# A change to a kernel

A Trainium2 kernel in Tile. Each change is traced through the code before it is run; then its result is given, and at the end why.

## The inputs

From the reference program:

~~~python
D_MODEL = 1024
BATCH = 1
SEQ = 256
DEPTH = 2
HEAD_DIM = 64
MOBA_HEADS = 8
SB_HEADS = 8
MOBA_WIDTH = MOBA_HEADS * HEAD_DIM
SB_WIDTH = SB_HEADS * HEAD_DIM
ATTN_IN = 3 * (MOBA_WIDTH + SB_WIDTH)
ATTN_OUT = MOBA_WIDTH + SB_WIDTH
MOBA_BLOCK = 256
MOBA_TOPK = 3
MOBA_Q_CHUNK = 32
SB_Q_BLOCK = 128
ROPE_THETA = 500000.0
ROPE_DIMS = HEAD_DIM // 4
GDN_HEADS = 8
GDN_HEAD_DIM = 128
GDN_WIDTH = GDN_HEADS * GDN_HEAD_DIM
GDN_IN = 4 * GDN_WIDTH + 2 * GDN_HEADS
GDN_CONV = 4
GDN_CHUNK = 64
FFN_HIDDEN = -(-8 * D_MODEL // (3 * 256)) * 256
N_EVEN = (DEPTH + 1) // 2
N_ODD = DEPTH // 2
EPS = 1e-6
CTX_LEN = 256
GRID_W = 64
D_FF = 2816
N_MOD = 9
D_MIX = 1024
F_GROUPS = 4
F_GROUP_DIM = 64
F_W = F_GROUPS * F_GROUP_DIM
CONV_HEADS = 4
CONV_HEAD_DIM = 64
CONV_W = CONV_HEADS * CONV_HEAD_DIM
CONV_K = 3
MLA_HEADS = 8
QK_NOPE = 64
QK_ROPE = 32
V_DIM = 64
Q_LORA = 384
KV_LORA = 256
MLA_OUT = MLA_HEADS * V_DIM
ROPE_BASE = 10000.0
AXIS_ROPE = QK_ROPE // 2
Q_BLOCK = 128
def setup_inputs(seed=0):
    out = dict(first_inputs(seed))
    for name, value in second_inputs(seed + 1).items():
        if name != "x":
            out[name + "_2"] = value
    return out
def setup_inputs(seed=0):
    import zlib
    import numpy as np
    out = dict(_drawn_inputs(seed))
    spreads = {}
    factors = {'norm_mix_g': 2.749,
     'gdn_norm_g': 4.95,
     'ctx_2': 3.817,
     'ffn1_norm_2': 8.0,
     'mix_norm_2': 5.676,
     'q_norm_2': 38.927,
     'kv_norm_2': 41.057,
     'ffn2_norm_2': 42.153,
     'final_norm_2': 8.129}
    for name, (base, spread) in spreads.items():
        noise = np.random.default_rng([zlib.crc32(name.encode()), seed]).standard_normal(out[name].shape)
        drawn = base * np.exp(spread * noise) if base else spread * noise
        out[name] = jnp.asarray(drawn.astype(out[name].dtype))
    for name, factor in factors.items():
        out[name] = (out[name] * factor).astype(out[name].dtype)
    return out
~~~

## The kernel

This version passes the check below. Parts that the changes do not touch are left out, as marked.

~~~python
import math
from contextlib import ExitStack
import numpy as np
import concourse.bass as bass
import concourse.tile as tile
from concourse import mybir
F32 = mybir.dt.float32
F32R = mybir.dt.float32r
I32 = mybir.dt.int32
AF = mybir.ActivationFunctionType
OP = mybir.AluOpType
AX = mybir.AxisListType
T = 256
D = 1024
KT = D // 128
FT = 2816 // 128
EPS = 1e-6
MODS_IN, MODS_OUT = 6, 10
THIRDS = [(0, 8), (8, 15), (15, 22)]
UNIT = 1024
NEG = -1.0e30
LOG_SET = "natural_log_exp_and_others"
SILU_SET = "silu_and_others"
ATTN_SCALE = 96.0 ** -0.5
def _mods(name, l, ch):
    return [("mod", (name, l, ch, kt), [(name, l, kt * 128, ch * 1024, 1024)]) for kt in range(KT)]
def _cols(key, name, l, c0, w=128, kts=KT):
    return ("mat", key, [(name, l, kt * 128, c0, w) for kt in range(kts)])
def _rows(key, name, l, m, k0, k1):
    return ("mat", key, [(name, l, k * 128, m * 128, 128) for k in range(k0, k1)])
def _spread(units, mods, every):
    out, mods = mods[:3], mods[3:]
    for i, u in enumerate(units):
        out.append(u)
        if i % every == every - 1 and mods:
            out.append(mods.pop(0))
    return out + mods
def _evenly(units, mods, a, b):
    n = len(units) - a - b
    out, k = [], 0
    for i, u in enumerate(units):
        out.append(u)
        while k < len(mods) and i >= a + k * n // len(mods):
            out.append(mods[k])
            k += 1
    return out
def _ffn_units(key, win, wout, l):
    u = []
    for t, (j0, j1) in enumerate(THIRDS):
        for j in range(j0, j1):
            u.append(_cols((key, "g", j), win, l, j * 128))
            u.append(_cols((key, "u", j), win, l, 2816 + j * 128))
        for m in range(KT):
            u.append(_rows((key, "o", t, m), wout, l, m, j0, j1))
    return u
# ... lines 56 to 69 left out
def plan():
    def A(l, *chs):
        return sum([_mods("ada_w", l, c) for c in chs], [])
    def B(l, *chs):
        return sum([_mods("w_mod_2", l, c) for c in chs], [])
# ... lines 75 to 98 left out
    u += _evenly(_ffn_units(("f", 1), "ffn_w_in", "ffn_w_out", 1), B(0, 1, 2), MODS_IN, MODS_OUT)
    u += _evenly(_ffn_units(("f1", 0), "ffn1_w_in_2", "ffn1_w_out_2", 0), B(0, 3, 4, 5, 6, 7), MODS_IN, MODS_OUT)
    u += _spread(_mix_units(0), B(0, 8), 2)
    u += _evenly(_ffn_units(("f2", 0), "ffn2_w_in_2", "ffn2_w_out_2", 0), B(1, 0, 1, 2, 3), MODS_IN, MODS_OUT)
    u += _evenly(_ffn_units(("f1", 1), "ffn1_w_in_2", "ffn1_w_out_2", 1), B(1, 4, 5, 6, 7), MODS_IN, MODS_OUT)
    u += _spread(_mix_units(1), B(1, 8), 2)
    u += _ffn_units(("f2", 1), "ffn2_w_in_2", "ffn2_w_out_2", 1)
    return u
PLAN = plan()
WIDTH = [sum(b[4] for b in x[2]) for x in PLAN]
OFFS = np.concatenate([[0], np.cumsum([w * 128 for w in WIDTH])]).tolist()
WTOTAL = OFFS[-1]
def pack_weights(inp):
# ... lines 112 to 117 left out
    arr["w_kr"] = np.tile(inp["w_in_2"][:, :, 1664:1696], (1, 1, 4))
# ... lines 119 to 128 left out
    for (kind, key, blocks), w, o in zip(PLAN, WIDTH, OFFS):
        v = out[o:o + 128 * w].reshape(128, w)
        c = 0
        for name, l, r0, c0, cw in blocks:
            a = arr[name] if l is None else arr[name][l]
            v[:, c:c + cw] = a[r0:r0 + 128, c0:c0 + cw]
            c += cw
    return out
def _vec(v):
    return np.ascontiguousarray(v.reshape(-1, 128).T)
COLS = {}
def _col_plan():
    o = 0
    for name, n in (("norm_mix_g", 16), ("norm_ffn_g", 16), ("ada_b", 96), ("final_norm_g", 8),
                    ("gdn_conv", 96), ("gdn_norm_g", 1), ("a_log", 1), ("dt", 1), ("c", 8),
                    ("b_mod_2", 144), ("ffn1_norm_2", 16), ("mix_norm_2", 16), ("ffn2_norm_2", 16),
                    ("final_norm_2", 8), ("conv_w_2", 12), ("q_norm_2", 6), ("kv_norm_2", 4),
                    ("c_2", 8), ("c_ctx_2", 8), ("inv_freq", 1)):
        COLS[name] = (o, n)
        o += n
    return o
NCOL = _col_plan()
def pack_cols(i):
    def pad(v):
        p = np.zeros((128, 1), np.float32)
        p[:v.size, 0] = v
        return p
    def lay(v):
        return np.concatenate([_vec(v[l]) for l in range(v.shape[0])], axis=1)
# ... lines 158 to 162 left out
    parts = {
        "norm_mix_g": lay(i["norm_mix_g"]), "norm_ffn_g": lay(i["norm_ffn_g"]), "ada_b": lay(i["ada_b"]),
        "final_norm_g": _vec(i["final_norm_g"]), "gdn_conv": conv1, "gdn_norm_g": _vec(i["gdn_norm_g"][0]),
        "a_log": pad(i["gdn_a_log"][0]), "dt": pad(i["gdn_dt_bias"][0]), "c": _vec(i["c"][0]),
        "b_mod_2": lay(i["b_mod_2"]), "ffn1_norm_2": lay(i["ffn1_norm_2"]), "mix_norm_2": lay(i["mix_norm_2"]),
        "ffn2_norm_2": lay(i["ffn2_norm_2"]), "final_norm_2": _vec(i["final_norm_2"]), "conv_w_2": conv2,
        "q_norm_2": lay(i["q_norm_2"]), "kv_norm_2": lay(i["kv_norm_2"]), "c_2": _vec(i["c_2"][0]),
# ... lines 170 to 172 left out
def constants():
# ... lines 174 to 188 left out
    st = np.where(p[:, None] < p[None, :], 0.0, NEG)
# ... lines 190 to 219 left out
    for g in range(2):
        s = slice(64 * g, 64 * g + 64)
        dd[s, 64 * g:64 * g + 64] = np.cos(ad) / 128.0
        dd[s, 128 + 64 * g:128 + 64 * g + 64] = np.sin(ad) / 128.0
# ... lines 224 to 229 left out
    c["rope2"] = np.concatenate([np.tile(np.cos(ang), (4, 1)), np.tile(np.sin(ang), (4, 1))], 1)
    return {k: np.ascontiguousarray(v.astype(np.float32)) for k, v in c.items()}
CONST = constants()
CONST_GROUPS = (("ident", "ones", "triu"),
# ... lines 234 to 236 left out
    def __init__(self, hi, lo):
        self.hi, self.lo = hi, lo
PHASES = {
    "attn": {"h": (512, 8), "qz": (512, 6), "v": (512, 4), "u": (256, 4), "og": (512, 8), "pz": (768, 3),
             "sm": (512, 2), "e": (768, 1), "pt": (768, 1), "tab": (512, 1), "t": (256, 2)},
    "ffn1": {"h": (512, 8), "t": (256, 4), "s": (256, 3), "hid": (512, 11), "macc": (1024, 2)},
    "ffn2": {"h": (512, 16), "t": (256, 4), "s": (512, 2), "hid": (512, 18), "macc": (1024, 2)},
    "gdn": {"h": (512, 8), "t": (256, 2), "qk": (512, 5), "v": (256, 5), "at": (384, 4), "lt": (384, 4),
            "vb": (256, 4), "dec": (384, 2), "kb": (256, 1), "m": (512, 2), "dt": (512, 3), "d": (512, 2),
            "y": (512, 2), "uu": (512, 2), "os": (512, 4), "ga": (256, 3)},
    "mix": {"h": (512, 18), "t": (256, 2), "raw": (512, 6), "tmp": (512, 4), "o": (512, 8), "p": (512, 2),
            "pt": (512, 2), "ru": (256, 1)},
}
LEAD = 2
TAIL = 3
class Builder:
    RAW, RAWM, SPL = 6, 3, 5
    LOOK, LOOKS = 12, 3
    def __init__(self, tc, es, a):
        self.tc, self.nc, self.a = tc, tc.nc, a
        def pool(name, bufs=1, **k):
            return es.enter_context(tc.tile_pool(name=name, bufs=bufs, **k))
        self.cp = pool("const")
        self.xp = pool("x")
        self.rp = pool("raw", self.RAW)
        self.rm = pool("rawm", self.RAWM)
        self.sp = pool("spl", self.SPL)
        self.np_ = pool("norm")
        self.sm = pool("small", 4)
        self.pp = pool("psum", space=bass.MemoryType.PSUM)
        self.pos = self.pd = self.ps = 0
        self.raw, self.spl = {}, {}
        self.mod = {}
        self.unsettled = None
        self.nt = 0
        self.pes = None
    def phase(self, name):
        if self.pes is not None:
            self.pes.close()
        self.pes = ExitStack()
        if name:
            self.tags = PHASES[name]
            self.wp = self.pes.enter_context(self.tc.tile_pool(name=name, bufs=1, reuse_waits="tile"))
    def t(self, tag, n=None, dt=F32):
        self.nt += 1
        c, b = self.tags[tag]
        return self.wp.tile([128, n or c], dt, name=f"{tag}_{self.nt}", tag=tag, bufs=b)
    def col(self, n):
        self.nt += 1
        return self.sm.tile([128, n], F32, name=f"s{self.nt}", tag="s")
    def keep(self, n, name):
        return self.cp.tile([128, n], F32, name=name)
    def nrm(self, tag, n, bufs):
        self.nt += 1
        return self.np_.tile([128, n], F32, name=f"{tag}_{self.nt}", tag=tag, bufs=bufs)
    def psum(self, tag, bufs):
        self.nt += 1
        return self.pp.tile([128, 512], F32, name=f"p{tag}_{self.nt}", tag=tag, bufs=bufs)
    def mm(self):
        return self.psum("mm", 3)
    def ax(self):
        return self.psum("ax", 3)
    def pump(self):
        nc = self.nc
        while self.pd < min(len(PLAN), self.pos + self.LOOK):
            kind, n, i = PLAN[self.pd][0], WIDTH[self.pd], self.pd
            p, tag = (self.rm, "rawm") if kind == "mod" else (self.rp, "raw")
            t = p.tile([128, UNIT], F32, name=f"r{i}", tag=tag)
            nc.sync.dma_start(t[:, :n], self.a["w"][OFFS[i]:OFFS[i] + 128 * n].rearrange("(p c) -> p c", p=128))
            self.raw[i] = t
            self.pd += 1
        ahead, i = 0, self.pos
        while i < self.pd and ahead < self.LOOKS:
            if PLAN[i][0] == "mat":
                ahead += 1
                if i >= self.ps:
                    n = WIDTH[i]
                    r = self.raw.pop(i)
                    h = self.sp.tile([128, UNIT], F32R, name=f"h{i}", tag="wh")
                    lo = self.sp.tile([128, UNIT], F32R, name=f"l{i}", tag="wl")
                    nc.scalar.copy(h[:, :n], r[:, :n])
                    nc.vector.tensor_tensor(lo[:, :n], r[:, :n], h[:, :n].bitcast(F32), op=OP.subtract)
                    self.spl[i] = Unit(h, lo)
                    self.ps = i + 1
            i += 1
    def get(self, key):
        self.flush()
        i = self.pos
        assert PLAN[i][1] == key, (PLAN[i][1], key)
        self.pump()
        self.pos += 1
        return self.spl.pop(i)
    def flush(self):
        while self.pos < len(PLAN) and PLAN[self.pos][0] == "mod":
            self.pump()
            r = self.raw.pop(self.pos)
            self.mod_unit(PLAN[self.pos][1], r)
            self.pos += 1
    def mm3(self, out, u, j, ah, al, start, stop, w=128):
        nc = self.nc
        wh, wl = u.hi[:, j * w:j * w + w], u.lo[:, j * w:j * w + w]
        nc.tensor.matmul(out, wh, ah, start=start, stop=False)
        nc.tensor.matmul(out, wh, al, start=False, stop=False)
        nc.tensor.matmul(out, wl, ah, start=False, stop=stop)
    def mmt(self, out, ah, al, u, j, start, stop, w=512):
        nc = self.nc
        wh, wl = u.hi[:, j * w:j * w + w], u.lo[:, j * w:j * w + w]
        nc.tensor.matmul(out, ah, wh, start=start, stop=False)
        nc.tensor.matmul(out, ah, wl, start=False, stop=False)
        nc.tensor.matmul(out, al, wh, start=False, stop=stop)
    def gemm(self, u, h, c0, c1, p=None):
        p = self.mm()[:, :c1 - c0] if p is None else p
        k = len(h)
        for j, (ah, al) in enumerate(h):
            self.mm3(p, u, j, ah[:, c0:c1], al[:, c0:c1], j == 0, j == k - 1)
        return p
    def lead(self, units, h, c0, c1):
        ps = [(self.ax if i % 2 else self.mm)()[:, :c1 - c0] for i in range(len(units))]
        k = len(h)
        for j, (ah, al) in enumerate(h):
            for u, p in zip(units, ps):
                self.mm3(p, u, j, ah[:, c0:c1], al[:, c0:c1], j == 0, j == k - 1)
        return ps
    def pair(self, tag, n):
        if n <= T:
            t = self.t(tag, 512, F32R)
            return t[:, :n], t[:, T:T + n]
        return self.t(tag, 512, F32R)[:, :n], self.t(tag, 512, F32R)[:, :n]
    def split(self, src, hi, lo):
        self.nc.scalar.copy(hi, src)
        self.nc.vector.tensor_tensor(lo, src, hi.bitcast(F32), op=OP.subtract)
        return hi, lo
    def log_set(self):
        self.tc.keep_in_program_order(self.nc.scalar.preload_act_table_set(LOG_SET))
    def mod_unit(self, key, r):
        self.settle()
        name, l, ch, kt = key
        s0, ns = (0, 1) if name == "ada_w" else (1, 2)
        if kt == 0:
            self.acc_mod = "macc" in self.tags
            if self.acc_mod:
                self.macc = [self.t("macc") for _ in range(ns)]
            else:
                self.pmod = self.psum("md", 1)
        if not self.acc_mod:
            self.mod_rows(self.pmod, self.cond[:, kt, :], r, kt == 0, kt == KT - 1)
            if kt == KT - 1:
                self.mod_end(key, self.pmod)
            return
        for s, a in enumerate(self.macc):
            e = self.mod_engine(s, kt)
            w = self.cond[:, kt, s0 + s:s0 + s + 1]
            if kt == 0:
                e.tensor_scalar(a, r, w, None, op0=OP.mult)
            else:
                e.scalar_tensor_tensor(a, r, w, a, op0=OP.mult, op1=OP.add)
        if kt == KT - 1:
            self.unsettled = key, s0, self.macc
    def mod_engine(self, s, kt):
        return self.nc.vector
    def mod_rows(self, p, w, r, start, stop):
        for g in range(4):
            self.nc.tensor.matmul(p[32 * g:32 * g + 32, :256], w, r[:, 256 * g:256 * g + 256],
                                  start=start, stop=stop)
    def settle(self):
        if self.unsettled is not None:
            key, s0, acc = self.unsettled
            self.unsettled = None
            p = self.psum("md", 1)
            for s, a in enumerate(acc):
                self.mod_rows(p, self.pick[:, s0 + s, :], a, s == 0, s == len(acc) - 1)
            self.mod_end(key, p)
    def mod_end(self, key, p):
        nc = self.nc
        name, l, ch, _ = key
        e = self.sm.tile([128, 256], F32, name=f"me{name}{l}{ch}", tag="me", bufs=1)
# ... lines 413 to 416 left out
        v = q[:, :256].rearrange("p (h g q) -> p g h q", h=2, g=4)
        ns = 1 if name == "ada_w" else 2
        t = self.keep(8 * ns, f"mod_{name}_{l}_{ch}")
        o, _ = COLS["ada_b" if ns == 1 else "b_mod_2"]
        nch = 6 if ns == 1 else 9
        b = self.cols[:, o + (l * nch + ch) * 8:o + (l * nch + ch) * 8 + 8]
        for s in range(ns):
            nc.vector.tensor_tensor(t[:, 8 * s:8 * s + 8].rearrange("p (g h) -> p g h", h=2),
                                    v[:, :, :, s if ns == 1 else 1 + s],
                                    b.rearrange("p (g h) -> p g h", h=2), op=OP.add)
            if ns == 2 and ch in (2, 8):
                nc.vector.tensor_scalar(t[:, 8 * s:8 * s + 8], t[:, 8 * s:8 * s + 8], 0.5, None, op0=OP.mult)
        self.mod[name, l, ch] = t
    def gain(self, name, l, gname, ch):
        t = self.mod[name, l, ch]
        o = COLS[gname][0] + 8 * l
        ns = 1 if name == "ada_w" else 2
        r = self.keep(8 * ns, f"gain_{name}_{l}_{ch}")
        for s in range(ns):
            self.nc.vector.scalar_tensor_tensor(r[:, 8 * s:8 * s + 8], t[:, 8 * s:8 * s + 8], 1.0,
                                                self.cols[:, o:o + 8], op0=OP.add, op1=OP.mult)
        return r
    def rsq(self, ss, inv):
        nc = self.nc
        r, y, a = self.nrm("r", T, 3), self.nrm("y", T, 2), self.nrm("a", T, 2)
        nc.scalar.activation(y, ss, AF.Ln, scale=inv, bias=self.eps)
        nc.scalar.activation(y, y, AF.Exp, scale=-0.5)
        nc.vector.tensor_tensor(a, y, y, op=OP.mult)
        nc.vector.scalar_tensor_tensor(a, ss, EPS / inv, a, op0=OP.add, op1=OP.mult)
        nc.vector.tensor_scalar(a, a, -0.5 * inv, 1.5, op0=OP.mult, op1=OP.add)
        nc.vector.tensor_tensor(r, y, a, op=OP.mult)
        return r
    def stats(self, total=KT):
        return {"acc": None, "first": {}, "n": {}, "total": total, "p": {}}
    def push(self, st, src, c0, c1):
        nc, tot = self.nc, st["total"]
        s = self.nrm("sq", 512, 2)
        c = slice(c0, c1)
        nc.scalar.activation(s[:, c], src[:, c], AF.Square)
        for g in range(c0 // T, c1 // T):
            n = st["n"][g] = st["n"].get(g, 0) + 1
            if n == 1:
                st["first"][g] = s
        if 1 < n < tot:
            if st["acc"] is None:
                st["acc"] = self.nrm("acc", 512, 1)
            a = st["acc"][:, c]
            e = nc.gpsimd if n < tot - 1 else nc.vector
            e.tensor_tensor(a, st["first"][c0 // T][:, c] if n == 2 else a, s[:, c], op=OP.add)
        if n == tot:
            for g in range(c0 // T, c1 // T):
                p = st["p"][g] = (self.ax() if g else self.psum("nm", 1))[:, :T]
                cg = slice(g * T, g * T + T)
                if tot > 1:
                    a = st["acc"] if tot > 2 else st["first"][g]
                    nc.tensor.matmul(p, self.ones, a[:, cg], start=True, stop=False)
                nc.tensor.matmul(p, self.ones, s[:, cg], start=tot == 1, stop=True)
    def enter(self, st, ns, A, B, lead):
        nc = self.nc
        h = [self.pair("h", ns * T) for _ in range(KT)]
        for s in range(ns):
            c = slice(s * T, s * T + T)
            r = self.rsq(st["p"][s], 1.0 / D)
            for k in range(KT):
                t = self.t("t")
                a, b = A[:, 8 * s + k:8 * s + k + 1], B[:, 8 * s + k:8 * s + k + 1]
                nc.vector.scalar_tensor_tensor(t, self.x[k][:, c], a, r, op0=OP.mult, op1=OP.mult)
                nc.scalar.activation(h[k][0][:, c], t, AF.Identity, bias=b)
                nc.vector.scalar_tensor_tensor(h[k][1][:, c], t, b, h[k][0][:, c].bitcast(F32),
                                               op0=OP.add, op1=OP.subtract)
            lead(h, s)
        return h
    def resid(self, m, p, c0, c1, gate):
        for s in range(c0 // T, c1 // T):
            v = self.x[m][:, s * T:s * T + T]
            self.nc.vector.scalar_tensor_tensor(v, p[:, s * T - c0:s * T + T - c0],
                                                gate[:, 8 * s + m:8 * s + m + 1], v, op0=OP.mult, op1=OP.add)
    def project_out(self, units, src, ns, gate, st, tail=True):
        n = ns * T
        lead = KT - TAIL if ns > 1 and tail else KT
        for m in range(lead):
            p = self.gemm(self.get(units(m)), src, 0, n)
            self.resid(m, p, 0, n, gate())
            if st is not None:
                self.push(st, self.x[m], 0, n)
        if lead < KT:
            us = [self.get(units(m)) for m in range(lead, KT)]
            for s in range(ns):
                for m in range(lead, KT):
                    p = self.gemm(us[m - lead], src, s * T, s * T + T)
                    self.resid(m, p, s * T, s * T + T, gate())
                    self.push(st, self.x[m], s * T, s * T + T)
    def ffn(self, key, st, ns, A, B, gate, more):
        nc = self.nc
        n = ns * T
        hid, us = {}, {}
        def act(j, pg, pu, c0, c1):
            s = self.t("s", n if ns > 1 else T)
            nc.scalar.activation(s[:, :c1 - c0], pg, AF.Silu)
            nc.vector.tensor_tensor(s[:, :c1 - c0], s[:, :c1 - c0], pu, op=OP.mult)
            if j not in hid:
                hid[j] = self.pair("hid", n)
            self.split(s[:, :c1 - c0], hid[j][0][:, c0:c1], hid[j][1][:, c0:c1])
        def lead(h, s):
            if s == 0:
                for j in range(LEAD):
                    us[j] = (self.get((key, "g", j)), self.get((key, "u", j)))
            ps = self.lead([u for j in range(LEAD) for u in us[j]], h, s * T, s * T + T)
            for j in range(LEAD):
                pg, pu = ps[2 * j:2 * j + 2]
                c = (s * T, s * T + T)
                act(j, pg, pu, *c)
        h = self.enter(st, ns, A, B, lead)
        new = self.stats() if more else None
        for t, (j0, j1) in enumerate(THIRDS):
            for j in range(max(j0, LEAD), j1):
                pg = self.gemm(self.get((key, "g", j)), h, 0, n)
                pu = self.gemm(self.get((key, "u", j)), h, 0, n)
                act(j, pg, pu, 0, n)
            if t == 2:
                self.log_set()
            self.project_out(lambda m: (key, "o", t, m), [hid[j] for j in range(j0, j1)], ns, gate,
                             new if t == 2 else None, tail=t == 2)
        return new
    def rope_tables(self):
        nc = self.nc
        pi = self.sm.tile([128, T], I32, name="pos_i", tag="me", bufs=1)
        nc.scalar.dma_start(pi, bass.AP(tensor=self.a["pos"].tensor, offset=self.a["pos"].offset,
                                        ap=[[0, 128], [1, T]]))
        ang, kk, rr = self.t("u"), self.t("u"), self.t("u")
        nc.vector.tensor_copy(kk, pi)
        o = COLS["inv_freq"][0]
        nc.vector.tensor_scalar(ang, kk, self.cols[:, o:o + 1], None, op0=OP.mult)
        tab = self.t("tab")
        magic = 12582912.0
        c1, c2 = 6.28125, 0.0019350051879882812
        c3 = 2 * math.pi - c1 - c2
        for i, (sh, add) in enumerate(((0.25, math.pi / 2), (0.0, 0.0))):
            nc.vector.tensor_scalar(kk, ang, 1 / (2 * math.pi), sh, op0=OP.mult, op1=OP.add)
            nc.vector.tensor_scalar(kk, kk, magic, None, op0=OP.add)
            nc.vector.tensor_scalar(kk, kk, magic, None, op0=OP.subtract)
            nc.vector.scalar_tensor_tensor(rr, kk, -c1, ang, op0=OP.mult, op1=OP.add)
            nc.vector.scalar_tensor_tensor(rr, kk, -c2, rr, op0=OP.mult, op1=OP.add)
            nc.vector.scalar_tensor_tensor(rr, kk, -c3, rr, op0=OP.mult, op1=OP.add)
            if add:
                nc.vector.tensor_scalar(rr, rr, add, None, op0=OP.add)
            nc.vector.tensor_scalar(rr, rr, math.pi, -math.pi, op0=OP.min, op1=OP.max)
            nc.scalar.activation(tab[:, i * T:i * T + T], rr, AF.Sin)
        return tab[:, :T], tab[:, T:]
    def vproj(self, key, h):
        ps = [self.mm(), self.mm()]
        for g in range(4):
            u = self.get((key, g))
            for i in range(2):
                kt = 2 * g + i
                ah, al = h[kt]
                for tt in range(2):
                    s = slice(128 * tt, 128 * tt + 128)
                    self.mmt(ps[tt], ah[:, s], al[:, s], u, i, kt == 0, kt == KT - 1)
        out = []
        for tt in range(2):
# ... lines 578 to 581 left out
    def headsplit(self, src):
        z = self.t("qz")
        self.nc.scalar.activation(z[:, :T], src, AF.Copy, scale=self.c["half"][:, 0:1])
        self.nc.vector.tensor_scalar(z[:, T:], src, self.c["half"][:, 1:2], None, op0=OP.mult)
        return z
    def av(self, pt, v, hp):
        nc = self.nc
        o = self.ax()
        for a in range(2):
            r = o[64 * a:64 * a + 64, :]
            h = slice((2 * hp + a) * 64, (2 * hp + a) * 64 + 64)
            nc.tensor.matmul(r[:, 0:128], v[0][:, h], pt[:, a, 0:128], start=True, stop=True)
            nc.tensor.matmul(r[:, 128:256], v[0][:, h], pt[:, a, 128:256], start=True, stop=False)
            nc.tensor.matmul(r[:, 128:256], v[1][:, h], pt[:, a, 256:384], start=False, stop=True)
        return self.split(o[:, :T], *self.pair("og", T))
    def moba_proj(self, h):
        nc = self.nc
        cos, sin = self.rope
        qz, ks = [], []
        for m in range(4):
            pq = self.gemm(self.get(("qa", m)), h, 0, T)
            pk = self.gemm(self.get(("ka", m)), h, 0, T)
            for p, i in ((pq, 0), (pk, 1)):
# ... lines 605 to 610 left out
                if i:
                    kk = self.x[m][:, T:]
                    nc.vector.tensor_tensor(kk, t, u, op=OP.add)
                    ks.append(kk)
                else:
                    nc.vector.tensor_tensor(t, t, u, op=OP.add)
                    qz.append(self.headsplit(t))
        return qz, ks, self.vproj("va", h)
    def softmax_rows(self, s, na, scale, P):
        nc = self.nc
        mx, tot = self.col(na), self.col(na)
        nc.vector.tensor_reduce(mx, s, axis=AX.X, op=OP.max)
        nc.vector.tensor_scalar(mx, mx, -scale, None, op0=OP.mult)
        for a in range(na):
            nc.scalar.activation(P[:, a], s[:, a], AF.Exp, scale=scale, bias=mx[:, a:a + 1],
                                 accum_out=tot[:, a:a + 1])
        nc.vector.reciprocal(tot, tot)
        for a in range(na):
            nc.vector.tensor_scalar(P[:, a], P[:, a], tot[:, a:a + 1], None, op0=OP.mult)
    def moba_scores(self, qkv, hp):
        nc = self.nc
        qz, ks, v = qkv
        P = self.t("pz").rearrange("p (a k) -> p a k", a=2)
        for qt in range(2):
            n = 128 * (qt + 1)
            s = self.mm().rearrange("p (a k) -> p a k", a=2)[:, :, :n]
            for a in range(2):
                q0 = a * T + qt * 128
                nc.tensor.matmul(s[:, a], qz[hp][:, q0:q0 + 128], ks[hp][:, :n], start=True, stop=True)
            sm = self.t("sm").rearrange("p (a k) -> p a k", a=2)[:, :, :n]
            mask = self.c["m_causal"][:, T - n:]
            nc.vector.tensor_tensor(sm, s, mask[:, None, :].to_broadcast([128, 2, n]), op=OP.add)
            self.softmax_rows(sm, 2, 0.125, P[:, :, 128 * qt:128 * qt + n])
        return P
    def moba_values(self, qkv, hp, P):
        nc = self.nc
        pt = self.t("pt").rearrange("p (a k) -> p a k", a=2)
        for a in range(2):
            p = self.ax()
            for i in range(3):
                nc.tensor.transpose(p[:, i * 128:i * 128 + 128], P[:, a, i * 128:i * 128 + 128], self.ident)
            (nc.scalar.copy if a else nc.vector.tensor_copy)(pt[:, a], p[:, :384])
        return self.av(pt, qkv[2], hp)
    def sb_proj(self, h):
        nc = self.nc
        qz, ks = [], []
        for m in range(4):
            pq = self.gemm(self.get(("qb", m)), h, 0, T)
            pk = self.gemm(self.get(("kb", m)), h, 0, T)
            qz.append(self.headsplit(pq))
            kk = self.x[4 + m][:, T:]
            nc.scalar.copy(kk, pk)
            ks.append(kk)
        return qz, ks, self.vproj("vb", h)
    def sb_scores(self, qkv, hp):
# ... lines 666 to 668 left out
        for a in range(2):
# ... lines 670 to 672 left out
            nc.tensor.matmul(s[:, 256:384], ks[hp][:, 128:256], qz[hp][:, o + 128:o + 256], start=True, stop=True)
            nc.vector.scalar_tensor_tensor(z[:, a], s[:, :384], 0.125, self.c["m_sb"], op0=OP.mult, op1=OP.add)
        nc.scalar.activation(e, z, AF.Abs)
        nc.scalar.activation(e, e, AF.Exp, scale=-1.0)
        nc.scalar.activation(e, e, AF.Ln, bias=1.0)
        nc.vector.scalar_tensor_tensor(e, z, 0.0, e, op0=OP.max, op1=OP.add)
        return z, e
    def sb_weights(self, z, e):
        nc = self.nc
        tl = self.c["tril"]
        for a in range(2):
            c = self.ax()
            nc.tensor.matmul(c[:, 0:128], tl, e[:, a, 0:128], start=True, stop=True)
            nc.tensor.matmul(c[:, 128:256], tl, e[:, a, 128:256], start=True, stop=False)
            nc.tensor.matmul(c[:, 128:256], self.ones, e[:, a, 256:384], start=False, stop=True)
            nc.tensor.matmul(c[:, 256:384], tl, e[:, a, 256:384], start=True, stop=True)
            nc.vector.tensor_tensor(z[:, a], z[:, a], c[:, :384], op=OP.subtract)
        nc.scalar.activation(z, z, AF.Exp)
    def attention(self, st, A, B, gate):
        h = self.enter(st, 1, A, B, lambda h, s: None)
        qa = self.moba_proj(h)
        P, oa, ob, ze = {}, [], [], {}
# ... lines 695 to 700 left out
        for i in range(6):
# ... lines 702 to 705 left out
            if i > 1:
                ob.append(self.av(ze[i - 2][0], qb[2], i - 2))
        new = self.stats()
        for s, o in ((0, oa), (1, ob)):
            for m in range(0, 8, 2):
                u = self.get(("ao", s, m))
                for i in range(2):
                    p = self.mm()[:, :T]
                    for j in range(4):
                        self.mm3(p, u, 4 * i + j, o[j][0], o[j][1], j == 0, j == 3)
                    self.resid(m + i, p, 0, T, gate())
                    if s:
                        self.push(new, self.x[m + i], 0, T)
# ... lines 719 to 749 left out
    def conv4(self, y, p, i):
        nc = self.nc
        o = COLS["gdn_conv"][0] + 4 * i
        w = [self.cols[:, o + j:o + j + 1] for j in range(4)]
        nc.vector.tensor_scalar(y, p, w[3], None, op0=OP.mult)
        for sft in (1, 2, 3):
            nc.vector.scalar_tensor_tensor(y[:, sft:], p[:, :T - sft], w[3 - sft], y[:, sft:],
                                           op0=OP.mult, op1=OP.add)
# ... lines 758 to 776 left out
    def bcol(self, i):
        return self.gb[:, i:i + 1].to_broadcast([128, 128])
# ... lines 779 to 781 left out
        at, lt = self.t("at"), self.t("lt")
# ... lines 783 to 814 left out
    def gdn_inverse(self, lts):
        nc = self.nc
        lev = self.c["m_lev"]
        def masked(n, pair):
            m = self.t("m")
            mv = m.rearrange("p (h b t) -> p h b t", h=2, b=2)
            for a in range(2):
                nc.gpsimd.tensor_tensor(mv[:, a], pair[a].rearrange("p (b t) -> p b t", b=3)[:, 0::2, :],
                                        lev[:, None, n * 128:n * 128 + 128].to_broadcast([128, 2, 128]), op=OP.mult)
            return m
        def tr(src):
            p = self.ax()
            for i in range(4):
                nc.tensor.transpose(p[:, i * 128:i * 128 + 128], src[:, i * 128:i * 128 + 128], self.ident)
            t = self.t("d")
            nc.scalar.copy(t, p)
            return t
        def prod(a, b):
            p = self.ax()
            for i in range(4):
                s = slice(i * 128, i * 128 + 128)
                nc.tensor.matmul(p[:, s], a[:, s], b[:, s], start=True, stop=True)
            return p
        G = range(len(lts))
# ... lines 839 to 862 left out
    def gdn_chain(self, heads, qkv):
        nc = self.nc
        mats = [self.gdn_mats(hd, *t) for hd, t in zip(heads, qkv)]
        G = range(len(heads) // 2)
# ... lines 867 to 907 left out
        return out
    def gdn(self, st, A, B, gate):
        nc = self.nc
        h = self.enter(st, 1, A, B, lambda h, s: None)
# ... lines 912 to 920 left out
        new = self.stats()
# ... lines 922 to 933 left out
    def mix(self, l, st, A, B, gate, ns):
        nc, c = self.nc, self.c
        no = T * ns
        raw, us = {}, {}
        first = (("kv", l, 0), ("kv", l, 1), ("kr", l), ("ql", l, 0))
        def put(key, p, c0, c1):
            if key not in raw:
                raw[key] = self.t("raw")
            nc.scalar.copy(raw[key][:, c0:c1], p)
        def lead(h, s):
            if s == 0:
                for key in first:
                    us[key] = self.get(key)
            for key in first:
                if key[0] != "ql" or s < ns:
                    cc = (s * T, s * T + T)
                    put(key, self.gemm(us[key], h, *cc), *cc)
        def normed(tiles, gname, cols):
            o = COLS[gname][0] + len(tiles) * l
            for s in range(cols // T):
                cc = slice(s * T, s * T + T)
                st = self.stats(len(tiles))
                for t in tiles:
                    self.push(st, t, s * T, s * T + T)
                r = self.rsq(st["p"][s], 1.0 / (128 * len(tiles)))
                for j, t in enumerate(tiles):
                    nc.vector.scalar_tensor_tensor(t[:, cc], t[:, cc], self.cols[:, o + j:o + j + 1], r,
                                                   op0=OP.mult, op1=OP.mult)
# ... lines 962 to 970 left out
        o = self.fourier(l, h, ns) + self.conv(l, h, ns)
        kv = [self.split(t, *self.pair("h", 512)) for t in kv]
        u = self.get(("uv", l))
        V = []
        for tt in range(4):
            ps = self.mm()
            s = slice(128 * tt, 128 * tt + 128)
            for kt in range(2):
                self.mmt(ps, kv[kt][0][:, s], kv[kt][1][:, s], u, kt, kt == 0, kt == 1)
# ... lines 980 to 982 left out
        K = []
        for p in range(4):
# ... lines 985 to 992 left out
            K += [a, b]
        ql = [self.split(t[:, :no], *self.pair("h", no)) for t in ql]
        for p in range(4):
            u = self.get(("uq", l, p))
            Q = []
            for i in range(2):
# ... lines 999 to 1002 left out
                nc.scalar.copy(q[:, :no], ps[:, :no])
                self.rope2(q, slice(64, 96) if i == 0 else slice(0, 32))
                Q.append(q)
            out = self.t("o")
            for s in range(ns):
                self.attend(Q, K[2 * p:2 * p + 2], V, p, s * T, 512 if s == 0 else 256, out)
            o.append(out)
        src = [self.split(t[:, :no], *self.pair("h", no)) for t in o]
        new = self.stats()
        self.project_out(lambda m: ("mo", l, m), src, ns, gate, new)
        return new
    def fourier(self, l, h, ns):
        nc, c = self.nc, self.c
        no = T * ns
        us, out = [], []
        for j in range(2):
            p = self.gemm(self.get(("f", l, j)), h, 0, no)
            t = self.t("tmp")
            nc.scalar.copy(t[:, :no], p)
            us.append(t)
            out.append(self.t("o"))
        for s in range(ns):
            P = []
            for nt in range(2):
                ps = self.ax()
                for j in range(2):
                    a = s * T + nt * 128
                    nc.tensor.matmul(ps[:, 256 * j:256 * j + 256], us[j][:, a:a + 128], c["dft_d"],
                                     start=True, stop=True)
                P.append(self.t("tmp"))
                nc.scalar.copy(P[nt], ps)
            for j in range(2):
                ps = self.ax()
                for i in range(4):
                    nt, cs = divmod(i, 2)
                    nc.tensor.matmul(ps[:, :T], P[nt][:, 256 * j + 128 * cs:256 * j + 128 * cs + 128],
                                     c["dft_n"][:, 512 * nt + 256 * cs:512 * nt + 256 * cs + 256],
                                     start=i == 0, stop=i == 3)
                nc.vector.tensor_copy(out[j][:, s * T:s * T + T], ps[:, :T])
        return out
    def conv(self, l, h, ns):
# ... lines 1044 to 1050 left out
        for j in range(2):
# ... lines 1052 to 1059 left out
            nc.vector.scalar_tensor_tensor(yv[:, :, 1:], gv[:, :, :T - 1], w[0], yv[:, :, 1:],
                                           op0=OP.mult, op1=OP.add)
            nc.vector.scalar_tensor_tensor(yv[:, :, :T - 1], gv[:, :, 1:], w[2], yv[:, :, :T - 1],
                                           op0=OP.mult, op1=OP.add)
            out.append(y)
        for j in range(2):
# ... lines 1066 to 1068 left out
    def rope2(self, t, rows):
        nc = self.nc
        ps = self.ax()
        nc.tensor.matmul(ps[:, :T], self.c["rot2"], t[:, :T], start=True, stop=True)
        u = self.t("ru")
        tab = self.c["rope2"]
        nc.vector.tensor_tensor(u[rows], ps[rows, :T], tab[rows, T:], op=OP.mult)
        nc.vector.tensor_tensor(t[rows, :T], t[rows, :T], tab[rows, :T], op=OP.mult)
        nc.vector.tensor_tensor(t[rows, :T], t[rows, :T], u[rows], op=OP.add)
    def attend(self, Q, K, V, hp, t0, nk, out):
        nc = self.nc
# ... lines 1080 to 1082 left out
        for a in range(2):
            hd = slice(64 * (2 * hp + a), 64 * (2 * hp + a) + 64)
            for qt in range(2):
                q = slice(t0 + 128 * qt, t0 + 128 * qt + 128)
                s = self.mm()
                nc.tensor.matmul(s[:, :nk], Q[a][:, q], K[a][:, k0:], start=True, stop=True)
                P = self.t("p")
# ... lines 1090 to 1099 left out
    def load_consts(self, i, tag):
        names = CONST_GROUPS[i]
        n = sum(CONST[x].shape[1] for x in names)
        t = self.cp.tile([128, n], F32, name=f"const{i}", tag=tag)
        self.nc.scalar.dma_start(t, self.a[f"const{i}"])
        o, c = 0, {}
        for x in names:
            c[x] = t[:, o:o + CONST[x].shape[1]]
            o += CONST[x].shape[1]
        return c
    def scaled(self, st, gname):
        r = self.rsq(st["p"][0], 1.0 / D)
        o = COLS[gname][0]
        for k in range(KT):
            v = self.x[k][:, :T]
            self.nc.vector.scalar_tensor_tensor(v, v, self.cols[:, o + k:o + k + 1], r, op0=OP.mult, op1=OP.mult)
            yield k, v
    def build(self):
        nc, a = self.nc, self.a
        self.cols = self.keep(NCOL, "cols")
        nc.scalar.dma_start(self.cols, a["cols"])
        self.x = []
        for k in range(KT):
            t = self.xp.tile([128, 512], F32, name=f"x{k}")
            nc.scalar.dma_start(t[:, :T], a["xT"][:, k])
            self.x.append(t)
        g0 = self.load_consts(0, "cst0")
        self.ident, self.ones, self.triu = g0["ident"], g0["ones"], g0["triu"]
        self.c = self.load_consts(1, "cst1")
        self.eps = self.keep(1, "eps")
        nc.vector.memset(self.eps, EPS)
        cond = self.cp.tile([128, KT, 32], F32, name="cond")
        self.cond = cond
        nc.gpsimd.memset(cond, 0.0)
        self.pick = self.cp.tile([128, 3, 32], F32, name="pick")
        nc.gpsimd.memset(self.pick, 0.0)
        for i, n in enumerate(("c", "c_2", "c_ctx_2")):
            nc.gpsimd.memset(self.pick[:, i, i:i + 1], 1.0)
            o = COLS[n][0]
            nc.scalar.activation(cond[:, :, i], self.cols[:, o:o + 8], AF.Silu)
        self.phase("attn")
        self.rope = self.rope_tables()
        self.log_set()
        st = self.stats()
        for k in range(KT):
            self.push(st, self.x[k], 0, T)
        def mods(name, l, i, gname):
            self.flush()
            self.settle()
            return self.gain(name, l, gname, i + 1), self.mod[name, l, i], lambda: self.mod[name, l, i + 2]
        for l in range(2):
            if l:
                self.phase("gdn")
            A, B, gate = mods("ada_w", l, 0, "norm_mix_g")
            st = (self.gdn if l else self.attention)(st, A, B, gate)
            self.dump(f"x{2 * l}")
            self.phase("ffn1")
            A, B, gate = mods("ada_w", l, 3, "norm_ffn_g")
            st = self.ffn(("f", l), st, 1, A, B, gate, True)
            self.dump(f"x{2 * l + 1}")
        new = self.stats()
        for k in range(KT):
            nc.scalar.dma_start(self.x[k][:, T:], a["ctxT"][:, k])
            self.push(new, self.x[k], T, 512)
        for k, v in self.scaled(st, "final_norm_g"):
            self.push(new, self.x[k], 0, T)
        self.dump("x3")
        self.c = self.load_consts(2, "cst1")
        st = new
        w = "w_mod_2"
        for l in range(2):
            last = l == 1
            self.phase("ffn2")
            A, B, gate = mods(w, l, 0, "ffn1_norm_2")
            st = self.ffn(("f1", l), st, 2, A, B, gate, True)
            self.dump(f"y{l}a")
            self.phase("mix")
            A, B, gate = mods(w, l, 3, "mix_norm_2")
            st = self.mix(l, st, A, B, gate, 1 if last else 2)
            self.dump(f"y{l}b")
            self.phase("ffn1" if last else "ffn2")
            A, B, gate = mods(w, l, 6, "ffn2_norm_2")
            st = self.ffn(("f2", l), st, 1 if last else 2, A, B, gate, True)
            self.dump(f"y{l}c")
        for k, v in self.scaled(st, "final_norm_2"):
            (nc.sync if k % 2 else nc.scalar).dma_start(a["out"][:, k], v)
        self.phase(None)
        assert self.pos == len(PLAN)
    def dump(self, name):
        pass
def body(tc, a):
    with ExitStack() as es:
        Builder(tc, es, a).build()
def arrays(inputs):
    inp = {k: np.asarray(v) for k, v in inputs.items()}
    r = {"w": pack_weights(inp), "cols": pack_cols(inp), "pos": np.ascontiguousarray(inp["positions"]).reshape(1, T)}
    for n, k in (("xT", "x"), ("ctxT", "ctx_2")):
        r[n] = np.ascontiguousarray(inp[k][0].T.reshape(KT, 128, T).transpose(1, 0, 2))
    for i, names in enumerate(CONST_GROUPS):
        r[f"const{i}"] = np.ascontiguousarray(np.concatenate([CONST[x] for x in names], axis=1))
    return r
def kernel(**inputs):
    import concourse.bacc as _bacc
    import concourse.tile as _tile
    from concourse import mybir as _mybir
    from concourse.bass_utils import run_bass_kernel_spmd as _run
    nc = _bacc.Bacc("TRN2", target_bir_lowering=False, num_devices=1)
    data = arrays(inputs)
    a = {}
    for name, v in data.items():
        a[name] = nc.dram_tensor(name, v.shape, _mybir.dt.from_np(v.dtype), kind="ExternalInput").ap()
    a["out"] = nc.dram_tensor("out", (128, KT, T), F32, kind="ExternalOutput").ap()
# ... lines 1212 to 1217 left out
~~~

## The check

Each version is built for the chip and then run in the instruction-level simulator with its race detector on. The run must end, and the outputs must be finite and agree with the reference within bounds. A version can fail by a data race, a semaphore race, a deadlock, NaN or inf, wrong values, a read of memory that it has not written, or a refusal by the build. The simulator fills memory that was never written with NaN and refuses most reads of bytes that still belong to an earlier tile. Tile gives a tile its slot at its first write; tiles of one tag take their slots in the order in which the code first writes them, while other ready work may be reordered; a deadlock over slots is found when the kernel is built.

## Change 1, to the kernel above

~~~diff
--- before.py
+++ after.py
@@ -270,6 +270,7 @@
         self.unsettled = None
         self.nt = 0
         self.pes = None
+        self.early = {}
     def phase(self, name):
         if self.pes is not None:
             self.pes.close()
@@ -277,21 +278,20 @@
         if name:
             self.tags = PHASES[name]
             self.wp = self.pes.enter_context(self.tc.tile_pool(name=name, bufs=1, reuse_waits="tile"))
+    def named(self, tag):
+        self.nt += 1
+        return f"{tag}_{self.nt}"
     def t(self, tag, n=None, dt=F32):
-        self.nt += 1
-        c, b = self.tags[tag]
-        return self.wp.tile([128, n or c], dt, name=f"{tag}_{self.nt}", tag=tag, bufs=b)
+        pool, (c, b) = (self.ep, self.early[tag]) if tag in self.early else (self.wp, self.tags[tag])
+        return pool.tile([128, n or c], dt, name=self.named(tag), tag=tag, bufs=b)
     def col(self, n):
-        self.nt += 1
-        return self.sm.tile([128, n], F32, name=f"s{self.nt}", tag="s")
+        return self.sm.tile([128, n], F32, name=self.named("s"), tag="s")
     def keep(self, n, name):
         return self.cp.tile([128, n], F32, name=name)
     def nrm(self, tag, n, bufs):
-        self.nt += 1
-        return self.np_.tile([128, n], F32, name=f"{tag}_{self.nt}", tag=tag, bufs=bufs)
+        return self.np_.tile([128, n], F32, name=self.named(tag), tag=tag, bufs=bufs)
     def psum(self, tag, bufs):
-        self.nt += 1
-        return self.pp.tile([128, 512], F32, name=f"p{tag}_{self.nt}", tag=tag, bufs=bufs)
+        return self.pp.tile([128, 512], F32, name=self.named("p" + tag), tag=tag, bufs=bufs)
     def mm(self):
         return self.psum("mm", 3)
     def ax(self):
@@ -471,21 +471,25 @@
                     a = st["acc"] if tot > 2 else st["first"][g]
                     nc.tensor.matmul(p, self.ones, a[:, cg], start=True, stop=False)
                 nc.tensor.matmul(p, self.ones, s[:, cg], start=tot == 1, stop=True)
-    def enter(self, st, ns, A, B, lead):
-        nc = self.nc
-        h = [self.pair("h", ns * T) for _ in range(KT)]
-        for s in range(ns):
-            c = slice(s * T, s * T + T)
-            r = self.rsq(st["p"][s], 1.0 / D)
-            for k in range(KT):
-                t = self.t("t")
-                a, b = A[:, 8 * s + k:8 * s + k + 1], B[:, 8 * s + k:8 * s + k + 1]
-                nc.vector.scalar_tensor_tensor(t, self.x[k][:, c], a, r, op0=OP.mult, op1=OP.mult)
-                nc.scalar.activation(h[k][0][:, c], t, AF.Identity, bias=b)
-                nc.vector.scalar_tensor_tensor(h[k][1][:, c], t, b, h[k][0][:, c].bitcast(F32),
-                                               op0=OP.add, op1=OP.subtract)
+    def enter(self, st, ns, A, B, lead, early=None):
+        h = early or [self.pair("h", ns * T) for _ in range(KT)]
+        if early:
+            lead(h, 1)
+        for s in range(1 if early else ns):
+            self.enter_stream(st, s, A, B, h)
             lead(h, s)
         return h
+    def enter_stream(self, st, s, A, B, h):
+        nc = self.nc
+        c = slice(s * T, s * T + T)
+        r = self.rsq(st["p"][s], 1.0 / D)
+        for k in range(KT):
+            t = self.t("t")
+            a, b = A[:, 8 * s + k:8 * s + k + 1], B[:, 8 * s + k:8 * s + k + 1]
+            nc.vector.scalar_tensor_tensor(t, self.x[k][:, c], a, r, op0=OP.mult, op1=OP.mult)
+            nc.scalar.activation(h[k][0][:, c], t, AF.Identity, bias=b)
+            nc.vector.scalar_tensor_tensor(h[k][1][:, c], t, b, h[k][0][:, c].bitcast(F32),
+                                           op0=OP.add, op1=OP.subtract)
     def resid(self, m, p, c0, c1, gate):
         for s in range(c0 // T, c1 // T):
             v = self.x[m][:, s * T:s * T + T]
@@ -506,7 +510,7 @@
                     p = self.gemm(us[m - lead], src, s * T, s * T + T)
                     self.resid(m, p, s * T, s * T + T, gate())
                     self.push(st, self.x[m], s * T, s * T + T)
-    def ffn(self, key, st, ns, A, B, gate, more):
+    def ffn(self, key, st, ns, A, B, gate, more, early=None, before_last=None):
         nc = self.nc
         n = ns * T
         hid, us = {}, {}
@@ -518,7 +522,7 @@
                 hid[j] = self.pair("hid", n)
             self.split(s[:, :c1 - c0], hid[j][0][:, c0:c1], hid[j][1][:, c0:c1])
         def lead(h, s):
-            if s == 0:
+            if not us:
                 for j in range(LEAD):
                     us[j] = (self.get((key, "g", j)), self.get((key, "u", j)))
             ps = self.lead([u for j in range(LEAD) for u in us[j]], h, s * T, s * T + T)
@@ -526,7 +530,7 @@
                 pg, pu = ps[2 * j:2 * j + 2]
                 c = (s * T, s * T + T)
                 act(j, pg, pu, *c)
-        h = self.enter(st, ns, A, B, lead)
+        h = self.enter(st, ns, A, B, lead, early)
         new = self.stats() if more else None
         for t, (j0, j1) in enumerate(THIRDS):
             for j in range(max(j0, LEAD), j1):
@@ -535,6 +539,8 @@
                 act(j, pg, pu, 0, n)
             if t == 2:
                 self.log_set()
+                if before_last:
+                    before_last()
             self.project_out(lambda m: (key, "o", t, m), [hid[j] for j in range(j0, j1)], ns, gate,
                              new if t == 2 else None, tail=t == 2)
         return new
@@ -1147,6 +1153,17 @@
             self.flush()
             self.settle()
             return self.gain(name, l, gname, i + 1), self.mod[name, l, i], lambda: self.mod[name, l, i + 2]
+        first = {}
+        def context():
+            new = first["st"] = self.stats()
+            for k in range(KT):
+                nc.scalar.dma_start(self.x[k][:, T:], a["ctxT"][:, k])
+                self.push(new, self.x[k], T, 512)
+            self.early = {"h": (512, 16)}
+            h = first["h"] = [self.pair("h", 512) for _ in range(KT)]
+            self.early = {}
+            first["mods"] = self.gain("w_mod_2", 0, "ffn1_norm_2", 1), self.mod["w_mod_2", 0, 0]
+            self.enter_stream(new, 1, *first["mods"], h)
         for l in range(2):
             if l:
                 self.phase("gdn")
@@ -1154,13 +1171,13 @@
             st = (self.gdn if l else self.attention)(st, A, B, gate)
             self.dump(f"x{2 * l}")
             self.phase("ffn1")
+            es2 = ExitStack()
+            if l:
+                self.ep = es2.enter_context(self.tc.tile_pool(name="early", bufs=1, side="right", reuse_waits="tile"))
             A, B, gate = mods("ada_w", l, 3, "norm_ffn_g")
-            st = self.ffn(("f", l), st, 1, A, B, gate, True)
+            st = self.ffn(("f", l), st, 1, A, B, gate, True, before_last=context if l else None)
             self.dump(f"x{2 * l + 1}")
-        new = self.stats()
-        for k in range(KT):
-            nc.scalar.dma_start(self.x[k][:, T:], a["ctxT"][:, k])
-            self.push(new, self.x[k], T, 512)
+        new = first["st"]
         for k, v in self.scaled(st, "final_norm_g"):
             self.push(new, self.x[k], 0, T)
         self.dump("x3")
@@ -1169,9 +1186,16 @@
         w = "w_mod_2"
         for l in range(2):
             last = l == 1
-            self.phase("ffn2")
-            A, B, gate = mods(w, l, 0, "ffn1_norm_2")
-            st = self.ffn(("f1", l), st, 2, A, B, gate, True)
+            if l:
+                self.phase("ffn2")
+                A, B, gate = mods(w, l, 0, "ffn1_norm_2")
+                st = self.ffn(("f1", l), st, 2, A, B, gate, True)
+            else:
+                self.phase("ffn2")
+                self.flush()
+                self.settle()
+                st = self.ffn(("f1", 0), st, 2, *first["mods"], lambda: self.mod[w, 0, 2], True, early=first["h"])
+                es2.close()
             self.dump(f"y{l}a")
             self.phase("mix")
             A, B, gate = mods(w, l, 3, "mix_norm_2")
~~~

### Trace

1. Hunks in order.
 - `__init__` adds `self.early = {}`.
 - `named` wraps the counter. `t` picks `self.ep` when the tag is in `self.early`; `col`, `nrm` and `psum` keep their tags and bufs.
 - `enter` is split. With `early` it calls `lead(h, 1)`, then handles stream 0 only. `enter_stream` holds the old loop (tags "t", "r", "y", "a").
 - `ffn` takes `early` and `before_last`, and its lead fetches weights on `if not us`. `before_last()` runs at t == 2, before `project_out`.
 - `build` adds `context()`: the context DMA into `x[k][:, T:]`, eight pushes on columns 256:512, sixteen early "h" tiles of 512 columns, the gain, and `enter_stream(new, 1, ...)`.
 - The pool "early" opens on the right side in layer 1. The old context loop is removed, and `new = first["st"]` is used after the ffn.
 - The first ffn2 uses `first["mods"]` and `first["h"]`, then `es2.close()`.

2. Weight order. Does the reversed lead break the key sequence? On the first call, with s = 1, `us` is empty, so g0, u0, g1, u1 are fetched in PLAN order. On the second call, with s = 0, `us` has two entries and nothing is fetched. For unchanged callers the first call is s = 0, as before. `context` calls neither `get` nor `flush`. The assert in `get` is met.

3. Are the modulation values ready inside `context`? `_ffn_units` gives 44 + 24 = 68 units, so n = 68 - 6 - 10 = 52 with 16 mods for channels 1 and 2. Mod k follows unit 6 + k*52//16: k = 7 after unit 28, k = 8 after unit 32, k = 15 after unit 54. The third third's input units are 46 to 59, so all 16 have been flushed when `context` runs. `mod_unit` starts with `self.settle()`, so channel 1 is entered in `self.mod` at k = 8. Channel 0 is absent from every printed unit list for layer 0; its place must be in the left-out plan lines before this ffn, because the next printed list already follows it. Channel 2 is still unsettled here, but it is read only through `lambda: self.mod[w, 0, 2]`, after the new `self.flush()` and `self.settle()`. This closes.

4. Space. Early h is 16 x 2048 = 32768 bytes.
 - ffn1 is 16384 + 4096 + 3072 + 22528 + 8192 = 54272 bytes; with early, 87040.
 - The gdn table is 16384 + 2048 + 10240 + 5120 + 6144 + 6144 + 4096 + 3072 + 1024 + 4096 + 6144 + 4096 + 4096 + 4096 + 8192 + 3072 = 88064 bytes, and gdn is closed before early opens. If its tags are all used, the new peak is lower by 1024 bytes.
 - In the first ffn2 the "h" tag is never asked for, because `early or [...]` short-circuits. That leaves 53248 + 32768 = 86016 bytes, the same as full ffn2.
 The full fixed total includes a left-out constant group, but no printed demand exceeds the gdn one.

5. `x[k][:, T:]` is now written earlier, before the residuals of the layer-1 ffn's last third. `resid` with ns = 1 touches columns 0:256 only, and the earlier key tiles in columns 256:512 belong to attention. Those writes and reads are on the same tiles, which Tile tracks. No unwritten read appears: each DMA precedes the Square of the same k.

6. Statistics tiles: can `context`'s statistics live across the ffn's own? `nrm("acc", 512, 1)` has one slot. In `ffn`, `new = self.stats()` runs before the loop, but `stats` only sets `"acc": None`; no tile exists yet. `context` then runs, with `new = first["st"] = self.stats()`.
 - k = 0: n = 1, and the sq tile is kept as `first`.
 - k = 1: n = 2, `st["acc"] is None`, so `acc` tile C is made; its columns 256:512 are written on GpSimd.
 - k = 2 to 6: n = 3 to 7, accumulation into C (the last on VectorE).
 - k = 7: n = 8, the ones-matmuls read C's columns 256:512 and sq into an "ax" bank. `enter_stream` consumes that bank in `rsq`.

7. Next comes `project_out` of the last third, with ns = 1, so lead = 8 and each m pushes columns 0:256 with the ffn's statistics.
 - m = 0: n = 1.
 - m = 1: n = 2, `acc` is None, so tile F is made with tag "acc". F is first written by `st["first"][0] + s`. With one slot, that write needs C released.
 - m = 7: the matmul reads F and fills `st["p"][0]`.

8. When is C released? After the ffn, `new = first["st"]`, and `for k, v in self.scaled(st, "final_norm_g"): self.push(new, self.x[k], 0, T)` pushes group 0 into the same dictionary.
 - k = 0: `n` for g = 0 is 1.
 - k = 1: n = 2, and `if st["acc"] is None` is false, since `st["acc"]` is C. So `a = st["acc"][:, c]` writes C's columns 0:256.
 - k = 2 to 6 read and write C again, and k = 7 has a matmul reading C.
 A tile's release depends on all its accessors, so C lives until that last matmul.

9. Do those late accesses depend on F? `scaled` starts with `r = self.rsq(st["p"][0], 1.0 / D)`, where `st` is the ffn's result. That PSUM tile is filled by the matmul `self.ones, a[:, cg]` with a = F. The scaled `v` uses `r`, and the Square of `v` feeds the write to C. The ring is: F's first write waits for C's release; C's release waits for the pushes of scaled x; those wait for `rsq`; `rsq` waits for the matmul on F. No spare slot exists, since bufs is 1.

10. Could reordering escape? C is made first in code order, and tiles of one tag are first written in that order, so F cannot take the slot before C. Even if it could, the earlier context pushes would not remove the data dependence. The removed block had put the context pushes after the ffn's last matmul, so F was finished before C began; moving them took that ordering away.

11. The remaining tags: sq has two slots, and in `context` `first` is last read at n = 2, so it frees normally. The group-0 `first` is made only later. "ax" has three slots, and the context bank is read at once by `enter_stream`. The early tiles have sixteen slots for eight pairs of two at n = 512. None adds another cycle.

12. Weighing: the weight order, modulation values and space close on printed lines. The one-slot "acc" tag closes a dependency ring on every schedule, which should be met while slots are assigned at build, before any simulated value exists. The forecast is a deadlock.

Verdict before the run: it deadlocks (chance of passing: 3 in 100).

### Result

The version deadlocked.

~~~text
DeadlockException: Deadlock detected!
Tile acc_1038_9782 (needed by I-9783, InstTensorTensor from kernel.py::465) is waiting for a slot of tag 'acc' of pool 'norm' (bufs=1); all of that tag's slots are held by acc_999_9632.
Tile sq_1040_9813 (needed by I-9814, InstActivation from kernel.py::455) is waiting for a slot of tag 'sq' of pool 'norm' (bufs=2); all of that tag's slots are held by sq_1035_9749, sq_1037_9780.
Tile h342_10065 (needed by I-10067, InstTensorCopy from kernel.py::317) is waiting for a slot of tag 'wh' of pool 'spl' (bufs=5); all of that tag's slots are held by h337_9914, h338_9946, h339_10047, h340_10053, h341_10059.
Tile r352_10334 (needed by I-10335, InstDMACopy from kernel.py::305) is waiting for a slot of tag 'raw' of pool 'raw' (bufs=6); all of that tag's slots are held by r342_9784, r343_9816, r345_9880, r347_9944, r349_10051, r351_10063.
Tile r495_15092 (needed by I-15093, InstDMACopy from kernel.py::305) is waiting for a slot of tag 'rawm' of pool 'rawm' (bufs=3); all of that tag's slots are held by r488_14778, r490_14820, r493_15080.
If the tiles on a line above must be live at the same time, raise bufs= for their tag or give some of them another tag.
  line 1236, in kernel: with _tile.TileContext(nc) as tc:
~~~

## Trying a fix

Steps 6 to 9 found this ring: `acc_999_9632` is the context's accumulator and `acc_1038_9782` the ffn's. The line `new = first["st"]` keeps the first alive. A repair must end its use inside `context()`; separate statistics for the scaled x do so without a second slot.

~~~diff
--- before.py
+++ after.py
@@ -1178,5 +1178,5 @@
             st = self.ffn(("f", l), st, 1, A, B, gate, True, before_last=context if l else None)
             self.dump(f"x{2 * l + 1}")
-        new = first["st"]
+        new = self.stats()
         for k, v in self.scaled(st, "final_norm_g"):
             self.push(new, self.x[k], 0, T)
~~~

The context's accumulator now has its last use in the matmul at k = 7 of `context()`, so the ffn's takes the slot, and the scaled x's follows after the ffn's matmul. The first ffn2 reads only `st["p"][0]`, because stream 1 was entered early, so nothing misses the context's entry. No bytes are added. What remains is a fault hidden behind this one: the early pool's space beside left-out demands, or the reversed lead. Both look sound on printed lines. Chance of passing: 88 in 100.

The patched version passed the check.

The run confirms that separate statistics for the scaled x remove the ring, and that nothing later needs the context's `p[1]` in that dictionary; the patched version was not run on a chip. The patch cures the fault and gives up no part of the change. The key `first["st"]` is now stored and never read. The text before the patch says that a repair must end the tile's use inside `context()`, which is too strict: a second `acc` slot, asked for in `push` by `self.nrm("acc", 512, 2)`, would also open this ring, since the ffn's `acc` would not wait for the context's. It costs 2048 bytes per partition and was not tried; whether those bytes are free rests on left-out lines.

## Why change 1 failed

A tile's slot is freed only after its last accessor, and tiles of one tag are first written in the order in which the code writes them. The message shows the full slot; the code supplies the later accessors, which step 8 lists from the printed pushes.

In the kernel before the change the same shared statistics were safe, because the context pushes came after the ffn. The ffn's `acc` had its last use before the context's was first written.

On a chip. The build stops while the instructions are being ordered, so no program exists and nothing reaches a chip.

The trace in hindsight. Steps 7 to 9 decided it: two `acc` tiles, one slot, and the older one still written after `rsq` of the newer. The recounted figures hold: 68 units, mods after units 28, 32 and 54, and 54272, 87040, 88064 and 86016 bytes.

The clause "Even if it could" in step 10 proves nothing. With F first in the slot, F would be released after its matmul and C could follow, as in the kernel before the change, so the order of first writes is needed to close the ring. Step 3 rests on left-out plan lines for channel 0, and step 4 leaves the fixed total open. The patched version keeps the early pool, the reversed lead and the moved modulation reads, and it passes, which settles those doubts for this check.

To carry over. When the first write of one tile moves ahead of another's under the same tag, list every later accessor of the tiles that then hold the tag's slots, including those reached through a saved dictionary. If all slots are held, check that at least one holder can be released without the work of the tile that waits.
